# A change to a kernel

A Trainium2 kernel in Tile for eight cores. Each change is traced through the code before it is run; then its result is given, and at the end why.

## The inputs

From the reference program:

~~~python
D_MODEL = 1024
BATCH = 1
SEQ = 512
DEPTH = 1
CHUNK = 64
EPS = 1e-6
ATT_HEADS = 16
ATT_KV_HEADS = 2
HEAD_DIM = 64
ATT_GROUP = ATT_HEADS // ATT_KV_HEADS
ATT_WIDTH = ATT_HEADS * HEAD_DIM
KV_WIDTH = ATT_KV_HEADS * HEAD_DIM
WINDOW = 128
WINDOW_CHUNKS = WINDOW // CHUNK
KEY_BLOCK = (WINDOW_CHUNKS + 1) * CHUNK
ROPE_DIM = HEAD_DIM // 4
ROPE_THETA = 500000.0
SG_BLOCK = 128
SG_GROUPS = 8
SG_WIDTH = 1024
SG_GROUP_WIDTH = SG_WIDTH // SG_GROUPS
N_BRANCHES = 2
IN_SIZES = [ATT_WIDTH, KV_WIDTH, KV_WIDTH, ATT_WIDTH,
            SG_WIDTH, SG_WIDTH, SG_WIDTH,
            N_BRANCHES * D_MODEL]
IN_WIDTH = int(sum(IN_SIZES))
IN_SPLITS = [int(s) for s in np.cumsum(IN_SIZES)[:-1]]
N_META = 16
D_MIX = D_MODEL
D_POOL = D_MIX // 4
POOL_WINDOWS = (2, 4, 8, 16)
POOL_GROUPS = len(POOL_WINDOWS)
POOL_GW = D_POOL // POOL_GROUPS
D_CONV = D_MIX // 4
CONV_K = 31
D_RNN = D_MIX - D_POOL - D_CONV
RG_HEADS = 8
RG_HD = D_RNN // RG_HEADS
RG_CONV_K = 4
RG_C = 8.0
def setup_float32(seed=0):
    out = dict(first_inputs(seed))
    for name, value in second_inputs(seed + 1).items():
        if name != "x":
            out[name + "_2"] = value
    return out
def setup_float32(seed=0):
    import zlib
    import numpy as np
    out = dict(_drawn_inputs(seed))
    spreads = {}
    factors = {'b_merge': 23.925,
     'att_sinks': 48.332,
     'sg_ln_g': 8.0,
     'sg_ln_b': 40.453,
     'convb_dw_b_2': 5.869,
     'convb_ln_g_2': 3.67,
     'convb_ln_b_2': 8.0,
     'rg_b_a_2': 62.499,
     'rg_b_x_2': 42.084,
     'sg_b': 3.02}
    for name, (base, spread) in spreads.items():
        noise = np.random.default_rng([zlib.crc32(name.encode()), seed]).standard_normal(out[name].shape)
        drawn = base * np.exp(spread * noise) if base else spread * noise
        out[name] = __import__('jax').numpy.asarray(drawn.astype(out[name].dtype))
    for name, factor in factors.items():
        out[name] = (out[name] * factor).astype(out[name].dtype)
    return out
def setup_inputs():
    return {k: jnp.asarray(v).astype(jnp.bfloat16) for k, v in setup_float32(0).items()}
~~~

## The kernel

This version passes the check below. Parts that the changes do not touch are left out, as marked.

~~~python
import numpy as np
import ml_dtypes
from concourse import mybir, bass
A = mybir.AluOpType
AF = mybir.ActivationFunctionType
AX = mybir.AxisListType
bf = mybir.dt.bfloat16
f32 = mybir.dt.float32
EPS = 1e-6
SH = ("core_a", "core_b", "hbm")
NB = 2
TB = 512 // NB
TT = TB // 128
NM = 16
# ... lines 15 to 26 left out
def _tables():
# ... lines 28 to 40 left out
    i64 = np.zeros((128, 64))
    for p in range(128):
        i64[p, p % 64] = 1.0
# ... lines 44 to 50 left out
    eye = np.eye(128)
    bfc = np.concatenate([eye, pm, i64, c, s], axis=1)
    return b(bfc), eye.astype(np.float32), b(pc)
def kernel(tc, ins, outs):
# ... lines 55 to 58 left out
    win_d = ins["w_in"][0].rearrange("(k p) n -> p k n", p=128)
    w2_d = ins["w_in_2"][0].rearrange("(k p) n -> p k n", p=128)
    col = lambda n: ins[n][0].rearrange("(k p) n -> p k n", p=128)
    bfc_d = nc.inline_tensor(bfc_np, name="bfconst")
    eye_d = nc.inline_tensor(eye_np, name="eyeconst")
# ... lines 64 to 75 stand in the diff
            base = name.split("_")[0][:-1]
            if base in TEMPS and name[-1].isdigit():
                if base == "pay":
                    base = name[:4]
                    if base not in ("pay7", "pay8", "pay6", "pay3"):
                        return P.tile(shape, dt, name=name)
                return W.tile(shape, dt, name=name, tag="xn" if base == "out" else base)
            return P.tile(shape, dt, name=name)
        def mmps():
            return PM.tile([128, 512], f32, name="mm")
        def msps():
            return PS.tile([128, 512], f32, name="ms")
        dma = nc.sync.dma_start
        xta = T([128, 4, 1024], bf, "xt")
        xt = [xta[:, t, :] for t in range(4)]
        cst = T([128, 1344], bf, "cst")
        identb = cst[:, 0:128]
        rotm = cst[:, 128:256]
        i64 = cst[:, 256:320]
# ... lines 95 to 97 left out
        dma(out=xt[0], in_=x_d[0:128, :])
        dma(out=cst[:, 0:320], in_=bfc_d[:, 0:320])
        dma(out=rowa[:], in_=ins["norm_g"][0].rearrange("(k p) -> k p", p=128))
        for t in range(1, 4):
            dma(out=xt[t], in_=x_d[t * 128:(t + 1) * 128, :])
        def wload(name, width, lo):
            w = T([128, 8, width], bf, name)
            dma(out=w[:], in_=win_d[:, :, bass.ds(lo, width)])
# ... lines 106 to 109 left out
        wq = wload("wq", 128, pid * 128)
        wkk = T([128, 8, 128], bf, "wkk")
        dma(out=wkk[:, :, 0:64], in_=win_d[:, :, bass.ds(kv * 64 + 1024, 64)])
# ... lines 113 to 117 left out
        gp.memset(rowb[:], 0.0)
        gp.memset(rows[:], 0.0)
# ... lines 120 to 124 left out
        wza = wload("wza", 128, pid * 128 + 1280)
# ... lines 126 to 131 left out
        wzs = wload("wzs", 128, pid * 128 + 4352)
        wga = wload("wga", 128, pid * 128 + 5376)
        wgs = wload("wgs", 128, pid * 128 + 6400)
        eye = T([128, 128], f32, "eye")
# ... lines 136 to 154 left out
        for c0 in (0, 64):
            dma(out=rows[34:35, c0:c0 + 64], in_=ins["rg_conv_b_2"][:, :])
# ... lines 157 to 166 left out
        wi2 = T([128, 8, 224], bf, "wi2")
        offs = [(0, 64, pid * 64 + 768), (64, 64, pid * 64 + 1280), (128, 32, pid * 32), (160, 32, pid * 32 + 256),
                (192, 32, pid * 32 + 512)]
        for o, w, lo in offs:
            dma(out=wi2[:, :, o:o + w], in_=w2_d[:, :, bass.ds(lo, w)])
        wax = T([64, 128], bf, "wax")
        dma(out=wax[:, 0:64], in_=ins["rg_w_a_2"][0, 0])
        dma(out=wax[:, 64:128], in_=ins["rg_w_x_2"][0, 0])
        pbd = T([128, 2, 128], bf, "pbd")
        gp.memset(pbd[:], 0.0)
# ... lines 177 to 181 left out
        wof = T([128, 4, 128], bf, "wof")
        wo2 = T([128, 8, 128], bf, "wo2")
        wo2_d = ins["w_out_2"][0]
        dma(out=wof[:], in_=wo2_d[0:512, :].rearrange("(k p) n -> p k n", p=128))
        dma(out=wo2[64:128, :, :], in_=wo2_d[512:1024, :].rearrange("(k p) n -> p k n", p=64))
# ... lines 187 to 191 left out
        late = dict(wo=wo, wi2=wi2, wo2=wo2, wup=wup)
        def load_late():
            wdn = T([128, 4, 1024], bf, "wdn")
            for k in range(4):
                dma(out=wdn[:, k, :], in_=col("w_down_2")[:, k, :])
            late["wdn"] = wdn
        nhalf = T([128, 16], f32, "nhalf")
        gp.memset(nhalf[:], -0.5)
        def powm(out, in_):
# ... lines 201 to 217 stand in the diff
        def mkcols(src, n, name):
            t = T([128, n], f32, name)
            tp = PT.tile([128, 1024], bf, name="tp")
            pe.transpose(tp[:, 0:n], src[:], identb[0:n, 0:n])
            ve.tensor_copy(t[:], tp[:, 0:n])
            return t
        gcol = mkcols(rowa, 8, "gcol")
        K = {}
        def C(i, n=1, lo=0, hi=128):
            return K["cols"][lo:hi, i:i + n]
        def prep_bias():
# ... lines 229 to 233 left out
            K.update(bmh=bmh, sinkf=sinkf, sgg=colb[:, 2:3])
            wkc = wkk[:, :, 64:128]
            gp.tensor_copy(wkc, wkk[:, :, 0:64])
        def prep_sg():
            wT = T([128, 128], bf, "sgwT")
            tp = PT.tile([128, 1024], bf, name="tp")
            pe.transpose(tp[:, 0:128], sgw[:], identb)
            ve.tensor_copy(wT[:], tp[:, 0:128])
# ... lines 242 to 244 left out
            ps = msps()
# ... lines 246 to 254 left out
            ps2 = msps()
# ... lines 256 to 260 left out
        def prep_rg():
            lam = C(36, lo=0, hi=64)
# ... lines 263 to 265 left out
            sc.activation(t[:, 2:3], t[:, 1:2], AF.Exp, scale=-1.0)
            sc.activation(t[:, 3:4], t[:, 2:3], AF.Ln, bias=1.0)
            ve.scalar_tensor_tensor(t[:, 4:5], t[:, 0:1], 0.0, t[:, 3:4], A.max, A.add)
            o = T([64, 2], f32, "rgsp")
            ve.tensor_scalar(o[:, 0:1], t[:, 4:5], -4.0, None, A.mult)
            ve.tensor_scalar(o[:, 1:2], t[:, 4:5], 4.0, None, A.mult)
            return o
        acc = T([128, 4], f32, "acc")
# ... lines 274 to 291 stand in the diff
                pe.matmul(ps[0:M, 0:TB], w[:, k, 0:M], hT[:, k, b * TB:(b + 1) * TB], start=k == 0, stop=k == 7)
            return ps
        def rope(ps, b, name):
            qb = T([128, TB], bf, f"{name}b{b}")
            sc.copy(qb[:], ps[:, 0:TB])
            ps2 = msps()
# ... lines 298 to 303 left out
        S = [dict() for _ in range(NB)]
# ... lines 305 to 308 left out
        def stageA_vs(t):
            ps = mmps()
            for k in range(8):
                pe.matmul(ps[:, 0:128], hT[:, k, t * 128:(t + 1) * 128], wvv[:, k, 64:192], start=k == 0, stop=k == 7)
            sc.activation(vgs[t][:], ps[:, 0:128], AF.Gelu)
            ve.bn_stats(lnst[:, t, :], vgs[t][:])
        def stageA_u():
            ps = mmps()
            for k in range(8):
                pe.matmul(ps[:], wu_[:, k, :], hT[:, k, :], start=k == 0, stop=k == 7)
            sc.activation(gu[:], ps[:], AF.Gelu)
        def stageA_qkv(b):
            ps = proj(wq, b)
            t1, t2 = rope(ps, b, "q")
            for j in range(2):
                pr = slice(64 * j, 64 * j + 64)
                ve.tensor_tensor(qbd[pr, b * NCH:(b + 1) * NCH, 64 * j:64 * j + 64],
                                 t1[pr, :].rearrange("p (c n) -> p c n", n=64),
                                 t2[pr, :].rearrange("p (c n) -> p c n", n=64), A.add)
            ps = proj(wkk, b)
            t1, t2 = rope(ps, b, "k")
            ve.tensor_tensor(kk[:, b * TB:(b + 1) * TB], t1[:], t2[:], A.add)
            ps = mmps()
            for i in range(TT):
                t = b * TT + i
                for k in range(8):
                    pe.matmul(ps[:, i * 64:(i + 1) * 64], hT[:, k, t * 128:(t + 1) * 128], wvv[:, k, 0:64],
                              start=k == 0, stop=k == 7)
            sc.copy(vpad[:, b * TT:(b + 1) * TT, 64:128], ps[:, 0:TT * 64].rearrange("p (t c) -> p t c", c=64))
# ... lines 338 to 355 left out
        def stageB_att(b, cc, q):
            s = S[b]
            op = msps()
            for mi in range(NCH // 2):
# ... lines 360 to 363 left out
                for par in range(2):
                    n = 2 * m + par
                    lo = max(0, n - 2) * 64
                    hi = (n + 1) * 64
# ... lines 368 to 379 left out
                for par in range(2):
                    n = 2 * m + par
                    c0 = (64 if par else 0) if m > 0 else 128
                    sc.activation(pt[:, n, c0:c0 + wid[par]], ps[:, par * 256:par * 256 + wid[par]], AF.Exp,
                                  bias=mx[:, 2 + par:3 + par], scale=0.125, accum_out=dn[:, par:par + 1])
                ve.tensor_tensor(dn[:, 2:4], dn[:, 0:2], mx[:, 4:6], A.add)
                ve.reciprocal(dn[:, 4:6], dn[:, 2:4])
                for par in range(2):
                    n = 2 * m + par
                    c0 = (64 if par else 0) if m > 0 else 128
# ... lines 390 to 392 left out
                tp = PT.tile([128, 1024], bf, name="tp")
# ... lines 394 to 417 left out
        def stage_ln(cc, q):
            g = q.buf("ln", 0)
# ... lines 420 to 423 left out
            ve.tensor_scalar(vr[:, 0:4], mv[:, :, 1], EPS, None, A.add)
            powm(vr[:, 4:8], vr[:, 0:4])
            K.update(mv=mv, vr=vr)
        def stageB_sg(b, cc, q, wT, rc):
            s = S[b]
            mv, vr = K["mv"], K["vr"]
            z = msps()
            for i in range(TT):
                vn = T([128, 128], bf, f"vn{b}_{i}")
                t = b * TT + i
                ve.tensor_scalar(vn[:], vgs[t][:], mv[:, t, 0:1], vr[:, 4 + t:5 + t], A.subtract, A.mult)
                pe.matmul(z[:, i * 128:(i + 1) * 128], vn[:], wT[:], start=True, stop=True)
            mix = T([128, TB], bf, f"mix{b}")
            for i in range(TT):
                sl = slice(i * 128, (i + 1) * 128)
                ve.scalar_tensor_tensor(mix[:, sl], z[:, sl], K["sgg"], rc[:], A.mult, A.add)
            sg = T([128, TB], bf, f"sg{b}")
            ve.tensor_tensor(sg[:], mix[:], s["su"][:], A.mult)
            q.send(cc, "sg", b, sg[:])
        def stageC(b, cc, q):
            s = S[b]
            psn = []
            for w, nm in ((wso, "sg"), (wao, "ag")):
                ps = mmps()
                g = q.buf(nm, b)
                for r in range(8):
                    pe.matmul(ps[:, 0:TB], w[:, r, :], g[:, r, :], start=r == 0, stop=r == 7)
                psn.append(ps)
            y1 = T([128, TB], bf, f"y1{b}")
            y2 = T([128, TB], bf, f"y2{b}")
            y = T([128, TB], bf, f"y{b}")
            ve.scalar_tensor_tensor(y1[:], s["tgs"][:], 1.0, psn[0][:, 0:TB], A.add, A.mult)
            ve.scalar_tensor_tensor(y2[:], s["tga"][:], 1.0, psn[1][:, 0:TB], A.add, A.mult)
            ve.tensor_tensor(y[:], y1[:], y2[:], A.add)
            q.send(cc, "y", b, y[:])
        og = T([128, 2], bf, "og")
        def prep_D():
            ve.memset(og[:, 0:1], 1.0)
            ve.tensor_tensor(og[:, 1:2], C(18), C(18), A.mult)
            xoT = T([128, 512], f32, "xoT")
# ... lines 464 to 470 stand in the diff
            s = S[b]
            ps = mmps()
            g = q.buf("y", b)
            for r in range(8):
                pe.matmul(ps[:, 0:TB], wo[:, r, :], g[:, r, :], start=r == 0, stop=r == 7)
            x2 = T([128, TB], f32, f"x2{b}")
# ... lines 477 to 503 stand in the diff
                    ve.tensor_scalar(dg[:, k, 64 * h:64 * h + 64], identb[:, 64:128], C(37 + k), None, A.mult)
            bax = T([128, 1], f32, "bax")
            ve.tensor_scalar(bax[:], C(35), 0.5, None, A.mult)
            mj = T([16, 1024], bf, "mj")
            ma = T([16, 4], f32, "ma")
            sc.activation(mj[:], meta[:], AF.Square, accum_out=ma[:, 0:1])
            ve.tensor_scalar(ma[:, 1:2], ma[:, 0:1], 1.0 / 1024, EPS, A.mult, A.add)
            powm(ma[:, 2:3], ma[:, 1:2])
            tp = PT.tile([128, 1024], bf, name="tp")
            for k in range(8):
                pe.transpose(tp[:, k * 16:(k + 1) * 16], meta[:, k * 128:(k + 1) * 128], identb[0:16, 0:16])
            g0 = q.full("x2", 0)
            ve.tensor_copy(g0[:, :, 0:NM], tp[:, 0:128].rearrange("p (k n) -> p k n", k=8))
            ps = msps()
# ... lines 518 to 523 stand in the diff
            pbT = T([128, 2, 128], bf, "pbT")
            cpT = T([128, 2, 256], bf, "cpT")
            for kt in range(2):
                pe.transpose(tp[:, kt * 128:(kt + 1) * 128], pbd[:, kt, :], identb)
            for ct in range(2):
# ... lines 529 to 612 stand in the diff
                pe.matmul(st[:, 2 * i + 1:2 * i + 2], csq[cs_, sl], ones32[cs_, :], start=True, stop=True)
# ... lines 614 to 620 stand in the diff
            sc.activation(th[:], tri[0:64, :], AF.Tanh, scale=rg[:, 1:2], bias=rg[:, 1:2])
            cg = cxh[0:64, 3 + q0:3 + q0 + TB]
            c2 = T([64, TB], bf, f"c2{b}")
            gp.tensor_tensor(c2[:], cg, cg, A.mult)
            gp.tensor_scalar(c2[:], c2[:], 0.044715, 1.0, A.mult, A.add)
            gp.tensor_tensor(c2[:], c2[:], cg, A.mult)
            ct = T([64, TB], bf, f"ct{b}")
            sc.activation(ct[:], c2[:], AF.Tanh, scale=0.7978845608028654)
            a2 = T([64, N], f32, f"a2{b}")
            ve.tensor_tensor(a2[:], aa[:], aa[:], A.mult)
            ve.scalar_tensor_tensor(a2[:], a2[:], 1.0, th[:], A.add, A.mult)
# ... lines 632 to 646 stand in the diff
            ve.tensor_scalar(lnh[cs_, :], C(42, 2, 32, 64), 0.5, None, A.mult)
        def stageF(b, cc, q):
            s = S[b]
            g = q.buf("cst", b)
            red = T([128, 2 * TT], f32, f"cred{b}")
            ve.tensor_reduce(red[:], g[:].rearrange("p r c -> p c r"), AX.X, A.add)
            w = T([128, 4 * TT], f32, f"cwk{b}")
            rv = red[:].rearrange("p (i c) -> p c i", c=2)
            mean, msq, var, rs = (w[:, j * TT:(j + 1) * TT] for j in range(4))
            ve.tensor_scalar(mean, rv[:, 0, :], 1.0 / 256, None, A.mult)
            ve.tensor_tensor(msq, mean, mean, A.mult)
# ... lines 658 to 671 stand in the diff
            ve.tensor_scalar(z[cs_, :], cv, C(42, lo=32, hi=64), C(43, lo=32, hi=64), A.mult, A.add)
            ve.scalar_tensor_tensor(s["pay4"][32:64, :], tb[cs_, :], 1.0, z[cs_, :], A.add, A.mult)
            q.send(cc, "mix", b, s["pay4"][:])
        onec2 = T([128, 1], bf, "onec2")
        gp.memset(onec2[:], 1.0)
        def stageG(b, cc, q):
            wo2 = late["wo2"]
            s = S[b]
            ps = mmps()
            g = q.buf("mix", b)
            for r in range(8):
# ... lines 683 to 709 stand in the diff
            for m in range(4):
                ps = mmps()
                for k in range(8):
                    pe.matmul(ps[:, 0:TB], wup[:, k, m * 128:(m + 1) * 128], g[:, k, 0:TB], start=k == 0, stop=k == 7)
                r = T([128, TB], bf, f"relu{b}_{m}")
                sc.activation(r[:], ps[:, 0:TB], AF.Relu)
                ve.tensor_tensor(hid[:, m, :], r[:], r[:], A.mult)
            for i in range(TT):
                pay = T([128, 8, 128], bf, f"pay7{b * TT + i}")
                for n in range(2):
                    ps = mmps()
                    for m in range(4):
                        pe.matmul(ps[:], hid[:, m, i * 128:(i + 1) * 128], wdn[:, m, n * 512:(n + 1) * 512],
                                  start=m == 0, stop=m == 3)
                    o = pay[:, n * 4:n * 4 + 4, :]
                    src = ps[:].rearrange("p (a b) -> p a b", a=4)
                    if n == 0:
                        sc.activation(o, src, AF.Copy, scale=red[:, 2 * TT + i:2 * TT + i + 1])
                    else:
                        ve.tensor_scalar(o, src, red[:, 2 * TT + i:2 * TT + i + 1], None, A.mult)
                q.a2a(cc, "dn", b * TT + i, pay[:])
        def stageI(b, cc, q):
            s = S[b]
            for i in range(TT):
                t = b * TT + i
                g = q.buf("dn", t)
                ps = mmps()
                for r in range(8):
                    pe.matmul(ps[:, 0:128], identb, g[:, r, :], start=r == 0, stop=r == 7)
                h4 = T([128, 128], f32, f"h4{t}")
                ve.tensor_tensor(h4[:], ps[:, 0:128], s["x3t"][:, i * 128:(i + 1) * 128], A.add)
                pay = T([128, 130], bf, f"pay8{t}")
                jk = T([128, 128], bf, f"jk{t}")
                sc.activation(jk[:], h4[:], AF.Square, accum_out=pay[:, 128:130].bitcast(f32))
                ve.tensor_tensor(pay[:, 0:128], h4[:], gfb[:], A.mult)
                q.send(cc, "fin", t, pay[:])
        def stageJ(b, cc, q):
            for i in range(TT):
                t = b * TT + i
                g = q.buf("fin", t)
                red = T([128, 3], f32, f"redf{t}")
# ... lines 751 to 757 stand in the diff
        class X:
            def __init__(self):
                self.bufs = {}
                self.off = {}
                self.idx = {}
                self.tiles = []
            def store(self, name, w, dt):
                t = T([128, 8, w], dt, name)
                self.tiles.append(t)
                return t
            def make(self, name, b, t, lo, w):
                self.bufs[name, b] = (t, lo, w)
                self.idx[name, b] = len(self.idx)
            def buf(self, name, b):
                t, lo, w = self.bufs[name, b]
                return t[:, :, lo:lo + w]
            def full(self, name, b):
                t, lo, w = self.bufs[name, b]
# ... lines 776 to 782 stand in the diff
                kw = kw or dict(repeat="R p f -> S p R f")
                inc = cc.remote_dma_broadcast_einops(dst, src, remote_sem=sem, **kw)
                cc.wait_inc(sem, inc, acquire=[acq])
            def a2a(self, cc, name, b, src):
                self.send(cc, name, b, src, rearrange="R p S f -> S p R f")
        q = X()
# ... lines 789 to 805 stand in the diff
        with tc.collective(replica_groups=G, shared_outs=[t[:] for t in q.tiles], sems=len(q.idx)) as cc:
            stageA_norm(0)
            prep_bias()
# ... lines 809 to 818 stand in the diff
            stage_ln(cc, q)
            stageB_sg(0, cc, q, *sgp)
            stageB_att(0, cc, q)
            stageA_qkv(1)
            stageA_gates(1)
            load_late()
            stageB_sg(1, cc, q, *sgp)
            stageB_att(1, cc, q)
# ... lines 827 to 847 stand in the diff
~~~

## The check

Each version is built for the chip and then run in the instruction-level simulator with its race detector on. The run must end, and the outputs must be finite and agree with the reference within bounds. A version can fail by a data race, a semaphore race, a deadlock, NaN or inf, wrong values, a read of memory that it has not written, or a refusal by the build. The simulator fills memory that was never written with NaN and refuses most reads of bytes that still belong to an earlier tile. Tile gives a tile its slot at its first write; tiles of one tag take their slots in the order in which the code first writes them, while other ready work may be reordered; a deadlock over slots is found when the kernel is built.

## Change 1, to the kernel above

~~~diff
--- before.py
+++ after.py
@@ -64,12 +64,12 @@
     pc_d = nc.inline_tensor(pc_np, name="poolconst")
     pid = nc.sync.partition_id()
     ve, sc, gp, pe = nc.vector, nc.scalar, nc.gpsimd, nc.tensor
-    with tc.sbuf_pool(name="sb", bufs=1) as P, tc.sbuf_pool(name="wk", bufs=1) as W, tc.psum_pool(name="psm", bufs=3) as PM, \
-            tc.psum_pool(name="pss", bufs=2) as PS, tc.psum_pool(name="pst", bufs=1) as PT:
+    with tc.sbuf_pool(name="sb", bufs=1) as P, tc.sbuf_pool(name="wk", bufs=2) as W, tc.psum_pool(name="psm", bufs=3) as PM, \
+            tc.psum_pool(name="pss", bufs=2) as PS, tc.psum_pool(name="pst", bufs=1) as PT, tc.psum_pool(name="psg", bufs=2) as PG:
         TEMPS = ("tza", "tzs", "szs", "gu", "qb", "qt", "qr", "kb", "kt", "kr", "y1", "y2", "sq", "sqt", "a2", "ib", "mu",
-                 "aa", "th", "tri", "xc", "bgr", "bt", "bv", "csq", "cg", "c2", "ct", "gg", "tb", "zc", "relu", "jk",
+                 "aa", "th", "tri", "xc", "bgr", "bt", "bv", "csq", "cg", "c2", "ct", "gg", "tb", "zc", "relu", "jk", "rd",
                  "hid", "xn", "mix", "vn", "x2", "h4", "pay", "out", "ag", "sg", "y")
-        SHARE = {"wdn": "hT", "mj": "junk"}
+        SHARE = {"wdn": "hT", "mj": "junk", "pay70": "wq", "pay71": "wkk", "pay72": "wza", "pay73": "wzs", "outp0": "wga", "outp1": "wgs"}
         def T(shape, dt, name):
             if name in SHARE or name in SHARE.values():
                 return P.tile(shape, dt, name=name, tag=SHARE.get(name, name))
@@ -201,17 +201,22 @@
             n = in_.shape[-1]
             gp.tensor_tensor(out, in_, nhalf[0:in_.shape[0], 0:n], A.pow)
         hT = T([128, 8, 512], bf, "hT")
+        dmy = T([128, 2], f32, "dmy")
+        ve.memset(dmy[:], 0.0)
+        def table(func):
+            sc.activation(dmy[0:1, 1:2], dmy[0:1, 0:1], func)
+        table(AF.Gelu)
         kk = T([128, 512], bf, "kk")
         vpad = T([128, 4, 192], bf, "vpad")
-        gp.memset(vpad[:], 0.0)
+        ve.memset(vpad[:], 0.0)
         qbd = T([128, 8, 128], bf, "qbd")
-        gp.memset(qbd[:], 0.0)
+        ve.memset(qbd[:], 0.0)
         pt = T([128, 8, 256], bf, "pt")
-        gp.memset(pt[:], 0.0)
+        ve.memset(pt[:], 0.0)
         pu = T([128, 31 + 528], bf, "pu")
-        gp.memset(pu[:], 0.0)
+        ve.memset(pu[:], 0.0)
         cxh = T([128, 3 + 528], bf, "cxh")
-        gp.memset(cxh[:], 0.0)
+        ve.memset(cxh[:], 0.0)
         hs = T([64, 528], f32, "hs")
         ones32 = T([64, 1], f32, "ones32")
         gp.memset(ones32[:], 1.0)
@@ -274,18 +279,24 @@
         rst = T([128, 8], f32, "rst")
         gB = gcol[:].unsqueeze(2).to_broadcast([128, 8, 128])
         junk = T([128, 1024], bf, "junk")
-        def stageA_norm(b):
-            for i in range(TT):
-                t = b * TT + i
-                sc.activation(junk[:], xt[t], AF.Square, accum_out=acc[:, t:t + 1])
-                ve.tensor_scalar(rst[:, t:t + 1], acc[:, t:t + 1], 1.0 / 1024, EPS, A.mult, A.add)
-                powm(rst[:, 4 + t:5 + t], rst[:, t:t + 1])
-                xn = T([128, 1024], bf, f"xn{t}")
-                ve.tensor_scalar(xn[:], xt[t], rst[:, 4 + t:5 + t], None, A.mult)
-                tp = PT.tile([128, 1024], bf, name="tp")
-                for k in range(8):
-                    pe.transpose(tp[:, k * 128:(k + 1) * 128], xn[:, k * 128:(k + 1) * 128], identb)
-                ve.tensor_tensor(hT[:, :, t * 128:(t + 1) * 128], tp[:].rearrange("p (k n) -> p k n", k=8), gB, A.mult)
+        def stageA_norm(t):
+            sc.activation(junk[:], xt[t], AF.Square, accum_out=acc[:, t:t + 1])
+            ve.tensor_scalar(rst[:, t:t + 1], acc[:, t:t + 1], 1.0 / 1024, EPS, A.mult, A.add)
+            powm(rst[:, 4 + t:5 + t], rst[:, t:t + 1])
+            rd = T([128, 128], bf, f"rd{t}")
+            ve.tensor_scalar(rd[:], identb, rst[:, 4 + t:5 + t], None, A.mult)
+            for h in range(2):
+                ps = mmps()
+                for k in range(4):
+                    kk_ = h * 4 + k
+                    pe.matmul(ps[:, k * 128:(k + 1) * 128], xt[t][:, kk_ * 128:(kk_ + 1) * 128], rd[:], start=True, stop=True)
+                n = 4 if h == 0 else 2
+                ve.tensor_tensor(hT[:, h * 4:h * 4 + n, t * 128:(t + 1) * 128],
+                                 ps[:, 0:n * 128].rearrange("p (k n) -> p k n", k=n), gB[:, h * 4:h * 4 + n, :], A.mult)
+                for k in range(n, 4):
+                    kk_ = h * 4 + k
+                    sc.activation(hT[:, kk_, t * 128:(t + 1) * 128], ps[:, k * 128:(k + 1) * 128], AF.Copy,
+                                  scale=gcol[:, kk_:kk_ + 1])
         def proj(w, b, M=128):
             ps = mmps()
             for k in range(8):
@@ -464,7 +475,7 @@
             tp = PT.tile([128, 1024], bf, name="tp")
             for t in range(4):
                 pe.transpose(tp[:, t * 128:(t + 1) * 128], xo[:, t, :], identb)
-            ve.tensor_copy(xoT[:], tp[:, 0:512])
+            sc.copy(xoT[:], tp[:, 0:512])
             return xoT
         def stageD(b, cc, q, xoT):
             wo = late["wo"]
@@ -477,27 +488,26 @@
             ve.scalar_tensor_tensor(x2[:], ps[:, 0:TB], 0.5, xoT[:, b * TB:(b + 1) * TB], A.mult, A.add)
             sq = T([128, TB], bf, f"sq{b}")
             sc.activation(sq[:], x2[:], AF.Square)
-            pay = T([128, TB + 4 * TT], bf, f"pay3{b}")
-            s["x2g"] = T([128, TB], f32, f"x2g{b}")
-            ve.tensor_scalar(pay[:, 0:TB], x2[:], C(18), None, A.mult)
+            pay = T([128, TB], bf, f"pay3{b}")
+            s["x2"] = x2
+            ve.tensor_scalar(pay[:], x2[:], C(18), None, A.mult)
+            q.send(cc, "x2", b, pay[:])
             st = msps()
             for i in range(TT):
                 pe.matmul(st[:, 2 * i:2 * i + 2], sq[:, i * 128:(i + 1) * 128], og[:], start=True, stop=True)
-            ve.tensor_copy(pay[:, TB:].bitcast(f32), st[:, 0:2 * TT])
-            q.send(cc, "x2", b, pay[:])
-            gp.tensor_scalar(s["x2g"][:], x2[:], C(18), None, A.mult)
+            pst = T([128, 2 * TT], f32, f"pst{b}")
+            ve.tensor_copy(pst[:], st[:, 0:2 * TT])
+            q.send(cc, "st2", b, pst[:])
         def prep_E():
             wi2 = late["wi2"]
-            wo2 = late["wo2"]
-            g2h = T([128, 8], f32, "g2h")
-            ve.tensor_scalar(g2h[:], C(8, 8), 0.5, None, A.mult)
-            ve.tensor_tensor(wi2[:, :, 0:160], wi2[:, :, 0:160], C(8, 8).unsqueeze(2).to_broadcast([128, 8, 160]), A.mult)
-            ve.tensor_tensor(wi2[:, :, 160:192], wi2[:, :, 160:192], g2h[:].unsqueeze(2).to_broadcast([128, 8, 32]), A.mult)
-            ve.tensor_tensor(wi2[:, :, 192:224], wi2[:, :, 192:224], C(8, 8).unsqueeze(2).to_broadcast([128, 8, 32]), A.mult)
+            for k in range(8):
+                sc.activation(wi2[:, k, :], wi2[:, k, :], AF.Copy, scale=C(8 + k))
             cofc = mkcols(cof, 16, "cofc")
+            for lo in (32, 96):
+                ve.tensor_scalar(cofc[lo:lo + 32, :], cofc[lo:lo + 32, :], 0.5, None, A.mult)
             cw = T([128, 16, 64], bf, "cw")
-            ve.tensor_tensor(cw[:], i64.unsqueeze(1).to_broadcast([128, 16, 64]),
-                             cofc[:].unsqueeze(2).to_broadcast([128, 16, 64]), A.mult)
+            for j in range(16):
+                gp.tensor_scalar(cw[:, j, :], i64, cofc[:, j:j + 1], None, A.mult)
             dg = T([128, 4, 128], bf, "dg")
             for k in range(4):
                 for h in range(2):
@@ -518,6 +528,9 @@
             pe.matmul(ps[:, 0:16], ma[:, 2:3].to_broadcast([16, 128]), eye[0:16, 0:16], start=True, stop=True)
             row0 = T([128, NM + TB], f32, "row0")
             ve.tensor_copy(row0[:, 0:NM], ps[:, 0:16])
+            return dict(cw=cw, dg=dg, bax=bax, row0=row0)
+        def prep_G():
+            wo2 = late["wo2"]
             for kt in range(2):
                 ve.tensor_scalar(wof[:, kt, :], wof[:, kt, :], C(44 + kt), None, A.mult)
             tp = PT.tile([128, 1024], bf, name="tp")
@@ -529,84 +542,77 @@
                 for dt in range(2):
                     o = 256 + dt * 256 + ct * 128
                     pe.transpose(tp[:, o:o + 128], cpw[:, ct, dt * 128:(dt + 1) * 128], identb)
-            ve.tensor_copy(pbT[:].rearrange("p a b -> p (a b)"), tp[:, 0:256])
-            ve.tensor_copy(cpT[:].rearrange("p a b -> p (a b)"), tp[:, 256:768])
+            sc.copy(pbT[:].rearrange("p a b -> p (a b)"), tp[:, 0:256])
+            sc.copy(cpT[:].rearrange("p a b -> p (a b)"), tp[:, 256:768])
             for half in range(2):
                 ps = msps()
                 for rr in range(4):
                     r = half * 4 + rr
                     pe.matmul(ps[0:32, rr * 128:(rr + 1) * 128], pbT[:, r // 4, (r % 4) * 32:(r % 4) * 32 + 32], wof[:, r // 4, :],
                               start=True, stop=True)
-                ve.tensor_copy(wo2[0:32, half * 4:half * 4 + 4, :], ps[0:32, :].rearrange("p (a b) -> p a b", a=4))
+                sc.copy(wo2[0:32, half * 4:half * 4 + 4, :], ps[0:32, :].rearrange("p (a b) -> p a b", a=4))
+                ps = msps()
                 for rr in range(4):
                     r = half * 4 + rr
-                    ps = msps()
                     for dt in range(2):
-                        pe.matmul(ps[0:32, 0:128], cpT[:, dt, r * 32:r * 32 + 32], wof[:, 2 + dt, :],
+                        pe.matmul(ps[0:32, rr * 128:(rr + 1) * 128], cpT[:, dt, r * 32:r * 32 + 32], wof[:, 2 + dt, :],
                                   start=dt == 0, stop=dt == 1)
-                    ve.tensor_scalar(wo2[32:64, r, :], ps[0:32, 0:128], 0.5, None, A.mult)
-            ve.tensor_scalar(wo2[64:128, :, :], wo2[64:128, :, :], 0.5, None, A.mult)
-            return dict(cw=cw, dg=dg, bax=bax, row0=row0)
-        def stageE(b, cc, q, E, rg):
+                sc.activation(wo2[32:64, half * 4:half * 4 + 4, :], ps[0:32, :].rearrange("p (a b) -> p a b", a=4), AF.Copy,
+                              scale=0.5)
+        def geo(b):
+            m0 = NM if b == 0 else 0
+            return m0, TB + m0, (0 if b == 0 else NM + b * TB), NM + b * TB
+        def stageEa(b, cc, q, E, rg):
             wi2 = late["wi2"]
             s = S[b]
             g = q.full("x2", b)
-            m0 = NM if b == 0 else 0
-            N = TB + m0
-            p0 = 0 if b == 0 else NM + b * TB
-            q0 = NM + b * TB
-            stv = g[:, :, m0 + TB:].bitcast(f32)
-            red = T([128, 2 * TT], f32, f"red{b}")
-            ve.tensor_reduce(red[:], stv.rearrange("p r c -> p c r"), AX.X, A.add)
-            ra = T([128, 2, TT], f32, f"ra{b}")
-            rv = red[:].rearrange("p (i c) -> p c i", c=2)
-            ve.tensor_scalar(ra[:, 0, :], rv[:, 0, :], 1.0 / 1024, EPS, A.mult, A.add)
-            rb = T([128, TT], f32, f"rb{b}")
-            ve.tensor_scalar(rb[:], ra[:, 0, :], EPS, None, A.mult)
-            ve.scalar_tensor_tensor(ra[:, 1, :], rv[:, 1, :], 1.0 / 1024, rb[:], A.mult, A.add)
-            rp = T([128, 2 * TT], f32, f"rp{b}")
-            powm(rp[:], ra[:].rearrange("p a b -> p (a b)"))
-            pr = msps()
-            for j in range(2):
-                for i in range(TT):
-                    c = j * TT + i
-                    pe.matmul(pr[:, c * 128:(c + 1) * 128], rp[:, c:c + 1].to_broadcast([128, 128]), eye[:], start=True, stop=True)
-            row = E["row0"] if b == 0 else T([128, TB], f32, f"row{b}")
-            ve.tensor_copy(row[:, m0:N], pr[:, TB:2 * TB])
-            s["h"] = T([128, TB], f32, f"h{b}")
-            ve.tensor_tensor(s["h"][:], s["x2g"][:], pr[:, 0:TB], A.mult)
+            m0, N, p0, q0 = geo(b)
+            psB = mmps()
+            for k in range(8):
+                pe.matmul(psB[0:96, 0:N], wi2[:, k, 128:224], g[:, k, 0:N], start=k == 0, stop=k == 7)
             psA = mmps()
             for k in range(8):
                 pe.matmul(psA[:, 0:N], wi2[:, k, 0:128], g[:, k, 0:N], start=k == 0, stop=k == 7)
-            psB = mmps()
-            for k in range(8):
-                pe.matmul(psB[0:96, 0:N], wi2[:, k, 128:224], g[:, k, 0:N], start=k == 0, stop=k == 7)
-            ve.tensor_tensor(cxh[:, 3 + p0:3 + p0 + N], psA[:, 0:N], row[:, 0:N], A.mult)
+            red = T([128, 2 * TT], f32, f"red{b}")
+            ve.tensor_reduce(red[:], q.buf("st2", b).rearrange("p r c -> p c r"), AX.X, A.add)
+            s["red"] = red
+            rv = red[:].rearrange("p (i c) -> p c i", c=2)
+            rb = T([128, 3 * TT], f32, f"rb{b}")
+            ve.tensor_scalar(rb[:, 0:TT], rv[:, 0, :], EPS / 1024, EPS * EPS, A.mult, A.add)
+            ve.scalar_tensor_tensor(rb[:, TT:2 * TT], rv[:, 1, :], 1.0 / 1024, rb[:, 0:TT], A.mult, A.add)
+            powm(rb[:, 2 * TT:], rb[:, TT:2 * TT])
+            pr = msps()
+            for i in range(TT):
+                pe.matmul(pr[:, i * 128:(i + 1) * 128], rb[:, 2 * TT + i:2 * TT + i + 1].to_broadcast([128, 128]), eye[:],
+                          start=True, stop=True)
+            row = E["row0"] if b == 0 else T([128, TB], f32, f"row{b}")
+            ve.tensor_copy(row[:, m0:N], pr[:, 0:TB])
             c0 = 30 + p0
             ve.tensor_tensor(pu[0:96, c0:c0 + N], psB[0:96, 0:N], row[0:96, 0:N], A.mult)
+            bt = T([64, N], bf, f"bt{b}")
+            sc.activation(bt[32:64, :], pu[64:96, c0:c0 + N], AF.Tanh, scale=0.5)
+            ve.tensor_tensor(cxh[:, 3 + p0:3 + p0 + N], psA[:, 0:N], row[:, 0:N], A.mult)
+            ve.scalar_tensor_tensor(pu[32:64, c0:c0 + N], bt[32:64, :], 1.0, pu[32:64, c0:c0 + N], A.add, A.mult)
+            ve.tensor_copy(pu[64:128, c0 - 1:c0 - 1 + N], pu[0:64, c0:c0 + N])
             pc = msps()
             for k in range(4):
                 pe.matmul(pc[:, 0:N], E["dg"][:, k, :], cxh[:, p0 + k:p0 + k + N], start=k == 0, stop=k == 3)
             xc = T([128, N], bf, f"xc{b}")
             ve.tensor_scalar(xc[:], pc[:, 0:N], C(34), None, A.add)
-            bt = T([64, N], bf, f"bt{b}")
-            sc.activation(bt[32:64, :], pu[64:96, c0:c0 + N], AF.Tanh, scale=0.5)
-            pg = msps()
-            pe.matmul(pg[:, 0:N], wax[:], xc[0:64, :], start=True, stop=True)
-            ve.scalar_tensor_tensor(pu[32:64, c0:c0 + N], bt[32:64, :], 1.0, pu[32:64, c0:c0 + N], A.add, A.mult)
-            ve.tensor_copy(pu[64:128, c0 - 1:c0 - 1 + N], pu[0:64, c0:c0 + N])
-            tri = T([128, N], f32, f"tri{b}")
-            sc.activation(tri[:], pg[:, 0:N], AF.Tanh, scale=0.5, bias=E["bax"][:, 0:1])
             pcv = msps()
             for j in range(16):
                 kp = 128 if j < 15 else 64
                 pe.matmul(pcv[0:64, 0:TB], E["cw"][0:kp, j, :], pu[0:kp, q0 + 2 * j:q0 + 2 * j + TB], start=j == 0, stop=j == 15)
+            pg = PG.tile([128, 512], f32, name="pg")
+            pe.matmul(pg[:, 0:N], wax[:], xc[0:64, :], start=True, stop=True)
+            tri = T([128, N], f32, f"tri{b}")
+            sc.activation(tri[:], pg[:, 0:N], AF.Tanh, scale=0.5, bias=E["bax"][:, 0:1])
             cv = T([64, TB], f32, f"cv{b}")
             csq = T([64, TB], f32, f"csq{b}")
             cs_ = slice(32, 64)
+            sc.activation(csq[cs_, :], pcv[cs_, 0:TB], AF.Square, bias=C(41, lo=32, hi=64))
             ve.tensor_scalar(cv[cs_, :], pcv[cs_, 0:TB], C(41, lo=32, hi=64), None, A.add)
-            sc.activation(csq[cs_, :], cv[cs_, :], AF.Square)
-            st = msps()
+            st = PG.tile([128, 512], f32, name="pg")
             for i in range(TT):
                 sl = slice(i * 128, (i + 1) * 128)
                 pe.matmul(st[:, 2 * i:2 * i + 1], cv[cs_, sl], ones32[cs_, :], start=True, stop=True)
@@ -614,7 +620,14 @@
             pay5 = T([128, 2 * TT], f32, f"pay5{b}")
             ve.tensor_copy(pay5[:], st[:, 0:2 * TT])
             q.send(cc, "cst", b, pay5[:])
-            s["cv"] = cv
+            pay = T([128, TB], bf, f"pay4{b}")
+            s["pay4"] = pay
+            ve.tensor_copy(pay[0:32, :], pcv[0:32, 0:TB])
+            s.update(cv=cv, tri=tri, xc=xc)
+        def stageEb(b, cc, q, E, rg):
+            s = S[b]
+            m0, N, p0, q0 = geo(b)
+            tri, xc, pay = s["tri"], s["xc"], s["pay4"]
             aa = T([64, N], f32, f"aa{b}")
             th = T([64, N], f32, f"th{b}")
             sc.activation(aa[:], tri[0:64, :], AF.Exp, scale=rg[:, 0:1], bias=rg[:, 0:1])
@@ -632,15 +645,23 @@
             mu = T([64, N], f32, f"mu{b}")
             ib = T([64, N], f32, f"ib{b}")
             ve.scalar_tensor_tensor(ib[:], tri[64:128, :], 1.0, xc[64:128, :], A.add, A.mult)
-            sc.activation(mu[:], a2[:], AF.Sqrt, scale=0.25)
+            sc.activation(mu[:], a2[:], AF.Sqrt, scale=0.0625)
+            table(AF.Exp)
             ve.tensor_tensor(ib[:], ib[:], mu[:], A.mult)
             ve.tensor_tensor_scan(hs[:, p0:p0 + N], aa[:], ib[:], 0.0 if b == 0 else hs[:, p0 - 1:p0], A.mult, A.add)
-            pay = T([128, TB], bf, f"pay4{b}")
-            s["pay4"] = pay
-            ve.tensor_copy(pay[0:32, :], pcv[0:32, 0:TB])
             gg = T([64, TB], bf, f"gg{b}")
             ve.scalar_tensor_tensor(gg[:], ct[:], 1.0, cg, A.add, A.mult)
             ve.tensor_tensor(pay[64:128, :], gg[:], hs[:, q0:q0 + TB], A.mult)
+            rv = s["red"][:].rearrange("p (i c) -> p c i", c=2)
+            ra = T([128, 2 * TT], f32, f"ra{b}")
+            ve.tensor_scalar(ra[:, 0:TT], rv[:, 0, :], 1.0 / 1024, EPS, A.mult, A.add)
+            powm(ra[:, TT:], ra[:, 0:TT])
+            pr = PG.tile([128, 512], f32, name="pg")
+            for i in range(TT):
+                pe.matmul(pr[:, i * 128:(i + 1) * 128], ra[:, TT + i:TT + i + 1].to_broadcast([128, 128]), eye[:],
+                          start=True, stop=True)
+            s["h"] = T([128, TB], f32, f"h{b}")
+            ve.scalar_tensor_tensor(s["h"][:], s["x2"][:], C(18), pr[:, 0:TB], A.mult, A.mult)
         lnh = T([64, 2], f32, "lnh")
         cs_ = slice(32, 64)
         def prep_F():
@@ -658,14 +679,12 @@
             ve.scalar_tensor_tensor(var, rv[:, 1, :], 1.0 / 256, msq, A.mult, A.subtract)
             ve.tensor_scalar(var, var, 0.0, EPS, A.max, A.add)
             powm(rs, var)
-            pr = msps()
+            cv = s["cv"][cs_, :]
             for j, a in ((0, mean), (1, rs)):
+                pr = msps()
                 for i in range(TT):
-                    o = j * TB + i * 128
-                    pe.matmul(pr[0:64, o:o + 128], a[:, i:i + 1].to_broadcast([128, 64]), eye[:], start=True, stop=True)
-            cv = s["cv"][cs_, :]
-            ve.tensor_tensor(cv, cv, pr[cs_, 0:TB], A.subtract)
-            ve.tensor_tensor(cv, cv, pr[cs_, TB:2 * TB], A.mult)
+                    pe.matmul(pr[0:64, i * 128:(i + 1) * 128], a[:, i:i + 1].to_broadcast([128, 64]), eye[:], start=True, stop=True)
+                ve.tensor_tensor(cv, cv, pr[cs_, 0:TB], A.subtract if j == 0 else A.mult)
             tb = T([64, TB], f32, f"tb{b}")
             sc.activation(tb[cs_, :], cv, AF.Tanh, scale=lnh[cs_, 0:1], bias=lnh[cs_, 1:2])
             z = T([64, TB], f32, f"zc{b}")
@@ -683,27 +702,29 @@
                 pe.matmul(ps[:, 0:TB], wo2[:, r, :], g[:, r, :], start=r == 0, stop=r == 7)
             x3 = T([128, TB], f32, f"x3{b}")
             ve.tensor_tensor(x3[:], s["h"][:], ps[:, 0:TB], A.add)
-            pay = T([128, TB + 2 * TT], bf, f"pay6{b}")
-            ve.tensor_scalar(pay[:, 0:TB], x3[:], C(19), None, A.mult)
+            pay = T([128, TB], bf, f"pay6{b}")
+            ve.tensor_scalar(pay[:], x3[:], C(19), None, A.mult)
+            q.send(cc, "x3", b, pay[:])
             sq = T([128, TB], bf, f"sq3{b}")
             sc.activation(sq[:], x3[:], AF.Square)
             st = msps()
             for i in range(TT):
                 pe.matmul(st[:, i:i + 1], sq[:, i * 128:(i + 1) * 128], onec2[:], start=True, stop=True)
-            ve.tensor_copy(pay[:, TB:].bitcast(f32), st[:, 0:TT])
-            q.send(cc, "x3", b, pay[:])
+            pst = T([128, TT], f32, f"pst3{b}")
+            ve.tensor_copy(pst[:], st[:, 0:TT])
+            q.send(cc, "st3", b, pst[:])
             tp = msps()
             for i in range(TT):
                 pe.transpose(tp[:, i * 128:(i + 1) * 128], x3[:, i * 128:(i + 1) * 128], eye[:])
             s["x3t"] = T([128, TB], f32, f"x3t{b}")
-            ve.tensor_copy(s["x3t"][:], tp[:, 0:TB])
+            sc.copy(s["x3t"][:], tp[:, 0:TB])
         def stageH(b, cc, q):
             wup = late["wup"]
             wdn = late["wdn"]
             s = S[b]
             g = q.buf("x3", b)
             red = T([128, 3 * TT], f32, f"red3{b}")
-            ve.tensor_reduce(red[:, 0:TT], g[:, :, TB:].bitcast(f32).rearrange("p r c -> p c r"), AX.X, A.add)
+            ve.tensor_reduce(red[:, 0:TT], q.buf("st3", b).rearrange("p r c -> p c r"), AX.X, A.add)
             ve.tensor_scalar(red[:, TT:2 * TT], red[:, 0:TT], 1.0 / 1024, EPS, A.mult, A.add)
             ve.reciprocal(red[:, 2 * TT:], red[:, TT:2 * TT])
             hid = T([128, 4, TB], bf, f"hid{b}")
@@ -751,7 +772,7 @@
                 ve.tensor_reduce(red[:, 0:1], g[:, :, 128:130].bitcast(f32).rearrange("p r c -> p c r"), AX.X, A.add)
                 ve.tensor_scalar(red[:, 1:2], red[:, 0:1], 1.0 / 1024, EPS, A.mult, A.add)
                 powm(red[:, 2:3], red[:, 1:2])
-                o = P.tile([128, 8, 128], bf, name=f"outp{t % 2}")
+                o = T([128, 8, 128], bf, f"outp{t % 2}")
                 ve.tensor_scalar(o[:], g[:, :, 0:128], red[:, 2:3], None, A.mult)
                 eng = nc.sync if i % 2 == 0 else nc.scalar
                 eng.dma_start(out=outs[0][0, t * 128:(t + 1) * 128, :], in_=o[:].rearrange("p a b -> p (a b)"))
@@ -776,7 +797,7 @@
                 return t[:, :, 0:lo + w]
             def send(self, cc, name, b, src, **kw):
                 dst = acq = self.buf(name, b)
-                if name in ("x2", "x3", "fin"):
+                if name == "fin":
                     dst = dst.bitcast(mybir.dt.uint16)
                     src = src.bitcast(mybir.dt.uint16)
                 sem = cc.sems[self.idx[name, b]]
@@ -789,17 +810,19 @@
         q.make("ln", 0, q.store("g_ln", 24, f32), 0, 24)
         for b in range(NB):
             g1 = q.store(f"gA{b}", TB, bf)
-            g2 = q.store(f"gB{b}", TB + 2 * TT, bf)
+            g2 = q.store(f"gB{b}", TB, bf)
             g3 = q.store(f"gC{b}", TB, bf)
             pre = NM if b == 0 else 0
-            g4 = q.store(f"gD{b}", pre + TB + 4 * TT, bf)
+            g4 = q.store(f"gD{b}", max(pre + TB, TT * 130), bf)
             q.make("sg", b, g1, 0, TB)
             q.make("ag", b, g2, 0, TB)
             q.make("y", b, g3, 0, TB)
-            q.make("x2", b, g4, pre, TB + 4 * TT)
+            q.make("x2", b, g4, pre, TB)
+            q.make("st2", b, q.store(f"gS{b}", 2 * TT, f32), 0, 2 * TT)
+            q.make("st3", b, q.store(f"gU{b}", TT, f32), 0, TT)
             q.make("cst", b, q.store(f"gE{b}", 2 * TT, f32), 0, 2 * TT)
             q.make("mix", b, g1, 0, TB)
-            q.make("x3", b, g2, 0, TB + 2 * TT)
+            q.make("x3", b, g2, 0, TB)
             for i in range(TT):
                 q.make("dn", b * TT + i, g3, i * 128, 128)
                 q.make("fin", b * TT + i, g4, i * 130, 130)
@@ -809,10 +832,12 @@
             stageA_norm(1)
             for t in range(2):
                 stageA_vs(t)
-            stageA_qkv(0)
+            stageA_norm(2)
+            stageA_norm(3)
             for t in range(2, 4):
                 stageA_vs(t)
             q.send(cc, "ln", 0, lnst[:].rearrange("p a b -> p (a b)"))
+            stageA_qkv(0)
             stageA_u()
             stageA_gates(0)
             sgp = prep_sg()
@@ -827,21 +852,25 @@
             K["cols"] = mkcols(rows, 48, "cols")
             stageC(0, cc, q)
             xoT = prep_D()
+            stageC(1, cc, q)
+            E = prep_E()
+            stageD(0, cc, q, xoT)
             rg = prep_rg()
-            E = prep_E()
+            table(AF.Exp)
             prep_F()
-            stageD(0, cc, q, xoT)
-            stageC(1, cc, q)
-            stageE(0, cc, q, E, rg)
             stageD(1, cc, q, xoT)
+            prep_G()
+            stageEa(0, cc, q, E, rg)
+            stageEa(1, cc, q, E, rg)
+            stageEb(0, cc, q, E, rg)
             stageF(0, cc, q)
-            stageE(1, cc, q, E, rg)
+            stageEb(1, cc, q, E, rg)
+            stageF(1, cc, q)
             stageG(0, cc, q)
-            stageF(1, cc, q)
+            stageG(1, cc, q)
             stageH(0, cc, q)
-            stageG(1, cc, q)
+            stageH(1, cc, q)
             stageI(0, cc, q)
-            stageH(1, cc, q)
             stageJ(0, cc, q)
             stageI(1, cc, q)
             stageJ(1, cc, q)
~~~

### Trace

**Step 1. Hunks.**
- Pools: `wk` bufs 1 to 2; new PSUM pool `psg` (2 slots, tag `pg`). `rd` joins TEMPS. SHARE maps `pay70..73` to `wq`, `wkk`, `wza`, `wzs`, and `outp0/1` to `wga`, `wgs`.
- Adds `dmy` and `table`; five memsets move to VectorE.
- `stageA_norm` is per t and uses a diagonal matmul instead of transposes.
- `xoT` is copied by ScalarE. stageD sends `x2`, then `st2` separately; `x2g` is removed.
- prep_E splits into prep_E and prep_G, and some 0.5 factors move.
- stageE splits into Ea and Eb; some PSUM tiles move to `pg`.
- stageF uses two `pr` tiles. stageG sends `x3` and `st3`; stageH reads both.
- Stores are resized, four keys are added, and stage order changes.

**Step 2. PSUM space.** The mm, ms, tp and pg tags need 3+2+1+2 = 8 banks. Each tile is 2 KiB (512 f32, or 1024 bf16). The Trainium skill gives 8 banks per partition, so this fits exactly.

**Step 3. SBUF space.** The W tags hold mostly 0.5 to 1 KiB per tile, with `hid` at 2 KiB. Doubling adds a few tens of KiB. `pay7` and `xn` leave W, and `outp` now reuses weight slots. Not every allocation is printed, so the total cannot be formed.

**Step 4. Shared tags.** Could `pay70` be written while `wq` is live, or could the two wait on each other? `wq` is [128,8,128] bf16, as is `pay70`. `T` tests `name in SHARE or name in SHARE.values()` first, so wload's `wq` takes tag `wq`. Printed reads of `wq` and `wkk` end at `stageA_qkv(1)`. Reads of `wza`, `wzs`, `wga` and `wgs` lie in left-out gate code called by `stageA_gates(1)`. stageH and stageJ come after. `outp0` is first written at t=0, then t=2; the second waits for the first output DMA, which waits on nothing later. No cycle.

**Step 5. stageA_norm.** t=0: `rd` = diag(r). The matmul with lhsT `xt[t][:, kk_*128:...]` gives out[f,tok] = x[tok,f]·r[tok], the required transpose. h=0: n=4, VectorE covers k 0..3 and the ScalarE loop is empty. h=1: n=2, VectorE writes hT rows 4,5 and ScalarE rows 6,7 with `gcol[:, 6:7]`, `gcol[:, 7:8]`. All eight rows are written. Four `start=True` matmuls share a bank. The skill says the flag clears bits, not data, and each is a complete group. VectorE and ScalarE reading one bank would collide on the chip, but Tile serializes same-bank pairs within a tensor. r is rounded to bf16, a relative error near 2^-9, similar to the former rounding of `xn`. `rd2` takes the slot of `rd0` after its matmuls.

**Step 6. Order of A.** norm(0), norm(1), vs(0), vs(1), norm(2), norm(3), vs(2), vs(3), send ln, qkv(0). Every hT column precedes its reader; `stageA_u` reads all 512 after norm(3). `load_late` reuses hT after the last hT reader, gates(1).

**Step 7. dmy and memsets.** `ve.memset(dmy[:], 0.0)` writes the element that `table` reads; its result is read by nothing. Gelu and Exp of 0 are finite.

**Step 8. Moved factors, convolution.** Formerly conv-a columns 160:192 carried 0.5. Now `(tanh+1)·a` is 2a·sigmoid. Is it compensated in both tap halves? `pu[64:128]` is the copy of `pu[0:64]`, so conv channels sit on rows 32:64 and 96:128. `for lo in (32, 96)` halves exactly those rows of `cofc` before `cw` is built. Pool rows 0:32 and 64:96 keep their taps. Equal. The scalings of `wi2` by `C(8 + k)` cover k=0..7 and all 224 columns.

**Step 9. Moved factor, recurrence.** The 0.5 on `wo2[64:128]` is gone. `scale=0.0625` under the Sqrt makes `mu` half its former value. The scan is linear and its carried state `hs[:, p0-1:p0]` is halved too, so `pay[64:128]` is halved. `wo2[32:64]` keeps `scale=0.5` in the ScalarE write.

**Step 10. prep_G accumulation.** In one `ps` tile, rr=0 runs dt=0 (start), dt=1; then rr=1 starts. Does rr=1's start lose rr=0? It clears bits only after rr=0 has finished, and the data stays; TensorE completes matmuls in order. Columns rr*128 are disjoint. `tp` is allocated inside prep_G and `wo2` is fetched there. prep_G comes before stageG.

**Step 11. Statistics.** `rb[:,0:2]` = m·EPS/1024 + EPS², equal to the former (m/1024+EPS)·EPS. powm receives width 2 for output and input. `pr` columns 0:256 feed `row[:, m0:N]`: b=0 gives 16:272 of row0, whose first 16 columns prep_E fills; b=1 gives 0:256. Eb forms h = x2·C(18)·r, the former x2g·r.

**Step 12. Ea(0), Ea(1), then Eb(0).** Does Ea(1) spoil what Eb(0) needs? Ea(0) writes cxh 3:275, Ea(1) 275:531; Eb(0) reads 19:275. pu for b=0 is written at 30:302; its taps read at most column 301 on rows 0:64 and, with j=14, 299 on rows 64:128, where the shifted copy reaches 300. Ea(1) starts its shifted write at 301. Its last tap reads column 557 (272+30+255), and 302:558 is written. `tri`, `xc` and `x2` each have two tiles and two W slots, so both stay live. `cv` and `pay4` are not W-tagged and have separate names.

**Step 13. PSUM slots in E.** ms order per Ea: pr, pc, pcv; pcv reuses pr's slot after the row copy, which precedes pc. pg order: pg, st, pg, st, pr, pr; each is read by tri, pay5 or h without needing a later pg tile. In stageF, the second `pr` gets the other ms slot. No slot cycle.

**Step 14. Exchanges.** `x2` for b=0 sits at 16:272 in width 272; b=1 has width max(256,260)=260. `fin` ends at 2·130=260 in both, and its f32 pairs start at bytes 256 and 516, 4-byte aligned. `st2` and `st3` have their own stores, f32 on both sides like `cst`. Each key gets one semaphore: `sems=len(q.idx)`, now 1+2·9+4+4 = 27. Reused stores keep their earlier pairing: mix after sg, x3 after ag, dn after y, fin after x2, and each reader of the old data is written before the new send. stageI(0) needs dn from H(0) only, and every core runs the same order.

**Step 15. New operands.** `gp.tensor_scalar(cw..., i64, cofc...)` touches SBUF only. ScalarE reads PSUM at partition 0 and writes SBUF at 32, quadrant-aligned. Square with bias `C(41)` equals squaring `cv`. `C(...)` is first used after `K["cols"]` is made; `rg` is made before Ea and `lnh` filled before F.

**Step 16. Weighing.** No step ended in a fault. The riskiest new access is Eb(0) using x2, tri and xc after stageD(1) and Ea(1) wrote theirs; `tc.sbuf_pool(name="wk", bufs=2)` closes it. Remaining risks are the unformed SBUF total and hidden lines. The forecast is a pass.

Verdict before the run: it passes the check (chance of passing: 87 in 100).

### Result

The version passed the check.

## Why change 1 passed

A near version deadlocked:

~~~text
concourse.bass_interp.DeadlockException: Deadlock detected!
Tile x21_980 (needed by I-981, InstTensorScalarPtr from kernel.py::488) is waiting for a slot of tag 'x2' of pool 'wk' (bufs=1); all of that tag's slots are held by x20_945.
If the tiles on a line above must be live at the same time, raise bufs= for their tag or give some of them another tag.
Core 0, ins I-983, InstActivation from kernel.py::490 deadlocked waiting for instruction I-981, InstTensorScalarPtr from kernel.py::488 to complete in instruction I-983
Core 0, ins I-985, InstTensorScalarPtr from kernel.py::493 deadlocked waiting for instruction I-981, InstTensorScalarPtr from kernel.py::488 to complete in instruction I-985
[cut]
~~~

From that version to this one:

~~~diff
--- before.py
+++ after.py
@@ -65,10 +65,10 @@
     pid = nc.sync.partition_id()
     ve, sc, gp, pe = nc.vector, nc.scalar, nc.gpsimd, nc.tensor
-    with tc.sbuf_pool(name="sb", bufs=1) as P, tc.sbuf_pool(name="wk", bufs=1) as W, tc.psum_pool(name="psm", bufs=3) as PM, \
+    with tc.sbuf_pool(name="sb", bufs=1) as P, tc.sbuf_pool(name="wk", bufs=2) as W, tc.psum_pool(name="psm", bufs=3) as PM, \
             tc.psum_pool(name="pss", bufs=2) as PS, tc.psum_pool(name="pst", bufs=1) as PT, tc.psum_pool(name="psg", bufs=2) as PG:
         TEMPS = ("tza", "tzs", "szs", "gu", "qb", "qt", "qr", "kb", "kt", "kr", "y1", "y2", "sq", "sqt", "a2", "ib", "mu",
                  "aa", "th", "tri", "xc", "bgr", "bt", "bv", "csq", "cg", "c2", "ct", "gg", "tb", "zc", "relu", "jk", "rd",
                  "hid", "xn", "mix", "vn", "x2", "h4", "pay", "out", "ag", "sg", "y")
-        SHARE = {"wdn": "hT", "mj": "junk"}
+        SHARE = {"wdn": "hT", "mj": "junk", "pay70": "wq", "pay71": "wkk", "pay72": "wza", "pay73": "wzs", "outp0": "wga", "outp1": "wgs"}
         def T(shape, dt, name):
             if name in SHARE or name in SHARE.values():
@@ -773,5 +773,5 @@
                 ve.tensor_scalar(red[:, 1:2], red[:, 0:1], 1.0 / 1024, EPS, A.mult, A.add)
                 powm(red[:, 2:3], red[:, 1:2])
-                o = P.tile([128, 8, 128], bf, name=f"outp{t % 2}")
+                o = T([128, 8, 128], bf, f"outp{t % 2}")
                 ve.tensor_scalar(o[:], g[:, :, 0:128], red[:, 2:3], None, A.mult)
                 eng = nc.sync if i % 2 == 0 else nc.scalar
~~~

The fragile place is `x2`. After the change stageD keeps the tile itself, `s["x2"] = x2`, and stageEb reads it late in `ve.scalar_tensor_tensor(s["h"][:], s["x2"][:], ...)`. Between those two points stageD(1) and `stageEa(1, cc, q, E, rg)` are written. `x20` and `x21` share W's tag `x2`, and `tc.sbuf_pool(name="wk", bufs=2)` gives each its own slot.

With `bufs=1` the near version's message says `x21_980` waits while "all of that tag's slots are held by x20_945". `x20` is freed only after stageEb(0) computes `h`. The return path is likely the tag `pg`, since the message does not print it: stageEb(0)'s `pr` comes after stageEa(1)'s two `pg` tiles in first-write order. Those tiles need the exchanged `x2` of block 1, which starts from `x21`. I-983 and I-985 are stageD's Square and payload scaling, stalled behind I-981.

The earlier kernel avoided this: `x2`'s last read was `gp.tensor_scalar(s["x2g"][:], ...)` inside stageD, and `x2g` is not in TEMPS, so each block had its own tile. The rule, that same-tag tiles share `bufs` slots and are first written in code order, comes from the stated check and the message.

On a chip. No chip run of this version is shown, and a pass in the simulator leaves that open.

The trace in hindsight. Step 12 decided it: "`tri`, `xc` and `x2` each have two tiles and two W slots", with step 16 naming `bufs=2` as the closing line. One statement is false: step 3 says that `pay7` leaves W, but `T` cuts `pay70` to the base `pay7`, which is not in TEMPS, so those four tiles already had their own places in P; what their sharing frees is space in P, and the verdict does not rest on it. The recounts agree: 8 PSUM banks, 27 semaphores, pu's last tap 557, `fin` ending at 260. Step 14 argued only from code order on one core; that peers have finished reading a reused store follows from the exchanges in between, which it did not spell out. Steps 4 and 6 rested on left-out gate code. The pass settles the open SBUF total of step 3. Step 13 listed the `pg` order correctly but did not use it to show what one `x2` slot would cause.

To carry over. When a change keeps a shared-tag temporary alive into a later stage, count how many tiles of that tag are live across the stages written in between. Check whether freeing the old one depends, through data or another tag's first-write order, on writing the new one.
